# A change to a kernel

A Trainium2 kernel in raw Bass. Each change is traced through the code before it is run; then its result is given, and at the end why.

## The inputs

From the reference program:

~~~python
D_MODEL = 1024
BATCH = 1
SEQ = 1024
DEPTH = 1
MIX_WIDTH = D_MODEL
ATT_WIDTH = MIX_WIDTH // 2
RWKV_WIDTH = MIX_WIDTH - ATT_WIDTH
HD_ATT = 64
H_ATT = ATT_WIDTH // HD_ATT
HD_RWKV = 64
H_RWKV = RWKV_WIDTH // HD_RWKV
Q_LORA = 256
KV_LATENT = 128
IDX_HEADS = 8
IDX_DIM = 64
TOPK_MAX = 256
Q_BLOCK = 128
NUM_BUCKETS = 32
MAX_DISTANCE = 128
DECAY_LORA = 64
AAA_LORA = 64
GATE_LORA = 160
GN_EPS = 64e-5
ATT_COLS = Q_LORA + KV_LATENT + IDX_DIM + IDX_HEADS
RWKV_COLS = 3 * RWKV_WIDTH + DECAY_LORA + AAA_LORA + GATE_LORA
IN_COLS = ATT_COLS + RWKV_COLS
D_FF = -(-8 * D_MODEL // 768) * 256
NORM_EPS = 1e-6
CHUNK = 64
CONV_DIM = D_MODEL // 2
CONV_WIDTH = 3
N_HEADS = 8
NOPE_DIM = 64
ROPE_DIM = 32
V_DIM = 64
Q_LORA_2 = 384
KV_LORA = 256
ROPE_THETA = 10000.0
D_FF_2 = 2816
PLE_DIM = 256
EPS = 1e-6
QK_DIM = NOPE_DIM + ROPE_DIM
SPLIT_SIZES = (CONV_DIM, CONV_DIM, CONV_DIM, Q_LORA_2, KV_LORA, ROPE_DIM, D_MODEL, D_MODEL)
_drawn_inputs = setup_inputs
def setup_inputs(seed=0):
    out = dict(first_inputs(seed))
    for name, value in second_inputs(seed + 1).items():
        if name != "x":
            out[name + "_2"] = value
    return out
def setup_inputs(seed=0):
    import zlib
    import numpy as np
    out = dict(_drawn_inputs(seed))
    spreads = {}
    factors = {'ffn_post_norm': 2.845,
     'q_norm': 4.461,
     'kv_norm': 3.725,
     'idx_k_norm': 5.228,
     'w_decay_up': 8.0,
     'a0': 2.678,
     'k_k': 8.0,
     'ln_x_gain': 3.24,
     'ln_x_bias': 7.032,
     'g_q_lat_2': 8.0,
     'g_kv_lat_2': 8.0,
     'b_ffn_conv_2': 7.71}
    for name, (base, spread) in spreads.items():
        noise = np.random.default_rng([zlib.crc32(name.encode()), seed]).standard_normal(out[name].shape)
        drawn = base * np.exp(spread * noise) if base else spread * noise
        out[name] = __import__('jax').numpy.asarray(drawn.astype(out[name].dtype))
    for name, factor in factors.items():
        out[name] = (out[name] * factor).astype(out[name].dtype)
    return out
~~~

## The kernel

This version passes the check below. Parts that the changes do not touch are left out, as marked.

~~~python
import concourse.bass as bass
from concourse import mybir
import numpy as np
F = mybir.dt.float32
BF = mybir.dt.bfloat16
I32 = mybir.dt.int32
FR = mybir.dt.float32r
ALU = mybir.AluOpType
ACT = mybir.ActivationFunctionType
AX = mybir.AxisListType.X
MUL, ADD, SUB, MAX, POW = ALU.mult, ALU.add, ALU.subtract, ALU.max, ALU.pow
T, D, NT = 1024, 1024, 8
# ... lines 13 to 18 left out
SLOT = 2048
# ... lines 20 to 45 left out
    offs, at = {}, 0
# ... lines 47 to 61 left out
    def up(self, event=None, by=1):
        self.n += by
        if event is not None:
            self.marks[event] = self.n
        return self.sem, by
    def mark(self, event):
        self.marks[event] = self.n
    def at(self, event):
        return self.sem, max(self.marks.get(event, 1), 1) if self.counting else self.marks[event]
    def own(self):
        return self.sem, max(self.n, 1)
    counting = True
class Blank:
    def wait_ge(self, *a, **k):
        return self
# ... lines 77 to 81 left out
        self.nc, self.base, self.at, self.end = nc, base, a, b
    def take(self, name, *shape, dt=F):
        n = int(np.prod(shape))
        self.at += -self.at % 8
        assert self.at + n <= self.end, (name, self.at, n, self.end)
        bytes_ = 2 if dt == BF else 4
        v = self.nc.alloc_sbuf_tensor_at(name, [128, n * 4 // bytes_], dt, offset=self.base + 4 * self.at).ap()
        self.at += n
        if len(shape) == 2:
            v = v.rearrange("p (a b) -> p a b", a=shape[0])
        if len(shape) == 3:
            v = v.rearrange("p (a b c) -> p a b c", a=shape[0], b=shape[1])
        return v
# ... lines 95 to 99 left out
    def put(self, key, n=None):
        i = self.count % self.n
        self.count += 1
        before = self.held.get(i)
# ... lines 104 to 109 left out
    def free(self, b):
        signal, event = self.until_[b]
        return signal.at(event)
    def until(self, b, signal, event):
        self.until_[b] = (signal, event)
# ... lines 115 to 122 left out
NSLOT = 5
# ... lines 124 to 126 left out
ROW_LOADS = [("mod", j, q) for j in (0, 1) for q in range(4)] + ["lora a", "lora b", "att a", "att b", ("rkv", 0), ("rkv", 1),
# ... lines 128 to 130 left out
_mods = [("mod", j, q) for j in (3, 4, 2, 5) for q in range(4)]
ROW_STEPS = []
for _c in range(1, 6):
    for _t in range(NT):
        ROW_STEPS.append(("rkv", _c, _t))
        if _c < 5 and _t in (5, 6, 7)[:3 if _c < 4 else 2]:
            ROW_STEPS.append(_mods.pop(0))
ROW_STEPS += _mods
for _s in ROW_STEPS:
# ... lines 140 to 147 stand in the diff
class Plan:
    pass
def layout(nc, I, out):
    K = Plan()
    K.nc, K.I, K.out = nc, I, out
    table, hot, corner, offs = constants()
    K.offs = offs
    base = -(-nc.sbuf_base // 32) * 32
    TOTAL = 53200
    K.W1 = W1 = TOTAL
    K.W0 = W0 = NSLOT * SLOT + 2904
    K.M0 = M0 = W0 + 8192
    K.HI0 = HI0 = W0 + 16384
    K.region = region = lambda a, b: Region(nc, base, a, b)
    K.psum = nc.alloc_psum_tensor("psum", [128, 4096], F).ap()
    K.T, K.V, K.S, K.G = Signal(nc, "tensor_done"), Signal(nc, "vector_done"), Signal(nc, "scalar_done"), Signal(nc, "pool_done")
    K.D = {}
# ... lines 165 to 170 left out
    K.slots = [region(i * SLOT, (i + 1) * SLOT).take("slot", SLOT) for i in range(NSLOT)]
    K.raws = [region(i * 1024, (i + 1) * 1024).take("raw", 1024) for i in range(4)]
# ... lines 173 to 175 left out
    K.wpairs = [pair(HI0 + 8192 + i * 2048, "wcut", 1024) for i in range(3)]
    K.xpairs = [pair(HI0 + (22528, 14336, 15360, 16384)[i], "xcut", 512) for i in range(4)]
    gl = region(NSLOT * SLOT, W0)
    K.ident, K.cols, K.CF, K.nhalf, K.cst = [gl.take(n, w) for n, w in (
        ("ident", 128), ("cols", 112), ("CF", 176), ("nhalf", 64), ("cst", 16))]
    K.AB = gl.take("AB", 6, 8)
    K.st = gl.take("st", 64)
    K.GB, K.GB2 = gl.take("GB", 1024), gl.take("GBB", 1024)
    K.m8 = gl.take("m8", 8)
    K.C, at = {}, 0
    for n, w in VECTORS:
        K.C[n] = at
        at += w // 128
    K.table = lambda n: I["c_table"][:, offs[n][0]:offs[n][0] + offs[n][1]]
    K.x1d = nc.dram_tensor("x_one", [1024, 1024], F).ap()
    K.x2d = nc.dram_tensor("x_two", [1024, 1024], F).ap()
# ... lines 192 to 203 stand in the diff
    def latents(a):
# ... lines 205 to 211 stand in the diff
    K.rl = [r.take("rl", 1024) for _ in range(2)]
# ... lines 213 to 224 stand in the diff
    K.front_at = ph.at + -ph.at % 8
    K.sig, K.aa, K.Pi, K.kk, K.Pm, K.tmp = [ph.take(n, 512) for n in ("sig", "aa", "Pi", "kk", "Pm", "tmp")]
    K.Pes = [ph.take("Pe", 512) for _ in range(3)]
    def five(reg, name, n):
        return [reg.take(name, 2, 512).rearrange("p a (w q n) -> p a w q n", w=2, q=4) for _ in range(n)]
    def heads(reg, name, n):
        return [reg.take(name, 2, 4, 64) for _ in range(n)]
    K.MK, K.XX, K.RR = five(ph, "MK", 2), five(ph, "XX", 2), five(ph, "RR", 3)
    K.TX, K.T1, K.LV = heads(ph, "TX", 2), heads(ph, "T1", 2), heads(spare, "LV", 2)
    K.PCs, K.sm, K.bon = ph.take("PC", 4, 8), ph.take("sm", 6, 8), ph.take("bon", 5, 8)
    K.aT, K.bT, K.kT = [spare.take(n, 4, 128) for n in ("aT", "bT", "kT")]
    K.rT = [spare.take("rT", 4, 128) for _ in range(3)]
    K.UT, K.Z = heads(spare, "UT", 2), heads(spare, "Z", 2)
    K.H, K.SA = spare.take("state", 4, 64), spare.take("SA", 2, 4, 64)
    K.Y, K.ysq = spare.take("Y", 512), spare.take("ysq", 512)
    K.gt = K.ysq
    K.vb, K.bt, K.kn = [[(mlow if i < (3, 3, 2)[k] else spare).take(n, 512) for i in range(4)] for k, n in enumerate(("vrow", "brow", "krow"))]
    K.ones = spare.take("ones", 128)
    K.tmy = lo.take("tmy", 512)
    mb = offs["cum"][0]
    K.mask = lambda n: K.mk[:, offs[n][0] - mb:offs[n][0] - mb + offs[n][1]]
    K.id64 = K.mask("id64")
    K.mk_src = I["c_table"][:, mb:mb + MASKS]
    r = region(W0, M0)
    K.back = r.take("spill", 4096)
    K.cqT2, K.ckv2, K.ckvT2 = latents(K.back)
    K.wuk, K.wuv, K.wukT = r.take("wuk", 8, 64), r.take("wuv", 8, 64), r.take("wukT", 4, 128)
    r, last = region(HI0 + 4224, W1), region(4 * SLOT, 5 * SLOT)
    K.qa = [r.take("qa", 1024) for _ in range(2)]
    K.qT1 = r.take("qTa", 1024)
    K.Lg = [r.take("Lg", 1024) for _ in range(2)]
    K.idbf, K.s1 = r.take("idbf", 64, dt=BF), r.take("sa", 4, 8)
    assert r.at <= K.front_at
    r.skip(K.front_at - r.at)
    K.Mh = [r.take("Mh", 1024) for _ in range(2)]
    assert r.at <= K.front_at + 6 * 512
    K.ya = r.take("ya", 8, 512)
# ... lines 262 to 264 left out
    K.pT = [r.take("pT", 8, 128) for _ in range(2)] + [last.take("pT", 8, 128), e.take("pT", 8, 128)]
    K.oT = [r.take("oT", 128) for _ in range(4)]
    K.kmem = lambda name, a, dt=F: region(a, a + 8192).take(name, 8, 1024, dt=dt)
    K.y = K.kmem("y", HI0)
    K.yw = K.kmem("yw", W0)
    K.hTa = K.kmem("hTa", HI0 + 14336)
    K.hi, K.lo = K.kmem("hT_hi", HI0, FR), K.kmem("hT_lo", HI0 + 14336, FR)
    K.f0 = region(W0, W0 + 16384).take("fS", 16, 1024)
    K.f1 = region(4096, 10240).take("fS", 6, 1024)
    K.xbufs = [[region(a + i * 1024, a + i * 1024 + 1024).take("xrow", 1024) for i in range(4)] for a in (4096, HI0 + 18432)]
    K.sqs = [region(a, a + 1024).take("sqq", 1024) for a in (8192, HI0 + 17408)]
    K.hT2 = K.kmem("hTb", W0 + 8192)
    K.hT4 = K.kmem("hTd", W0)
    H0 = W0 + 16384
    lo, r = region(W0, M0), region(H0, W1)
    K.obT, K.qlT, K.kpe = lo.take("obT", 4, 1024), lo.take("qlT", 3, 1024), lo.take("kpe", 8, 32)
    K.kvlT, K.trig = r.take("kvlT", 2, 1024), r.take("trig", 2, 128)
    P8 = r.at
    K.lat, K.sq2 = r.take("lat", 8, 672), r.take("sqb", 8, 384)
    K.pos_i, K.pos_f, K.pos, K.invf = r.take("posi", 128), r.take("posf", 128), r.take("pos", 8), r.take("invf", 16)
    K.ang, K.nn, K.rr = r.take("ang", 128), r.take("nn", 128), r.take("rr", 128)
    r = region(P8, W1)
    K.qkb, K.Vv = r.take("qkb", 8, 384), r.take("Vv", 8, 256)
    K.qT, K.kT2, K.crn = r.take("qT", 4, 1024), r.take("kTb", 4, 1024), r.take("crn", 1024)
    K.ro = region(r.at, W1).take("ro", 4, 512)
    last = region(4 * SLOT, 5 * SLOT)
    K.Lg2 = [r.take("Lgb", 1024) for _ in range(3)] + [last.take("Lgb", 1024)]
    K.pT2 = [r.take("pTb", 8, 128) for _ in range(3)] + [last.take("pTb", 8, 128)]
    K.s2, K.ob = r.take("sb", 4, 8), r.take("ob", 2, 256)
    K.yaT = region(W0 + 4096, W0 + 8192).take("yaT", 4, 1024)
    r = region(4096, NSLOT * SLOT)
    K.tb = [r.take("tb", 1024) for _ in range(3)]
    K.wo = [[r.take("wo", 4, 128) for _ in range(2)] for _ in range(2)]
    K.tbf = region(HI0 + 22528, HI0 + 23552).take("tb", 1024)
    K.pin = region(4096, 6144).take("pin", 8, 256)
    K.ppT = region(6144, 8192).take("ppT", 2, 1024)
# ... lines 301 to 304 left out
    K.cuts, K.loads, K.turn_bank = 0, 0, {}
    K.ring, K.bank = Ring(NSLOT), Banks((K.D["misc"], "ident"))
def bank(K, b, n=1):
    return K.psum[:, b * 512:(b + n) * 512]
def col(K, name, k=0):
    return K.cols[:, K.C[name] + k:K.C[name] + k + 1]
def ring_load(sp, K, key, src, kt, cols):
    i, before = K.ring.put(key)
# ... lines 313 to 316 left out
def ring_tile(K, key, kt, cols):
    i = K.ring.slot[key]
    return K.slots[i][:, 0:kt * cols].rearrange("p (k c) -> p k c", k=kt), K.D[f"w{i}"]
# ... lines 320 to 329 left out
def proj_sync(sp, K):
    I, D, V = K.I, K.D, K.V
# ... lines 332 to 348 left out
    sp.dma_start(K.oh[0:33, :], I["c_hot"]).then_inc(*D["hot"].up("hot", 16))
    for key in ROW_LOADS:
# ... lines 351 to 365 stand in the diff
        mm = pe.matmul(p[:, 0:n], K.hT[:, k, t * 128:(t + 1) * 128], w[:, k, 0:n], start=k == 0, stop=k == 7, skip_group_check=True)
    return mm
def proj_tensor(pe, K):
    T, V, S, D, B = K.T, K.V, K.S, K.D, K.bank
# ... lines 370 to 376 left out
    for t in range(NT):
# ... lines 378 to 384 left out
        tr.then_inc(*T.up(("xT", t)))
        B.until(b, V, ("xe", t))
# ... lines 387 to 393 stand in the diff
        w, landed = ring_tile(K, key, 8, 256 if key == "lora a" else 32)
        b = 2 + 2 * m
        pe.wait_ge(*landed.at(key))
# ... lines 397 to 399 left out
        for k in range(8):
            for half in range(2):
                h = slice(half * 512, (half + 1) * 512)
                mm = pe.matmul(p[0:M, h], w[:, k, a:a + M], K.hT[:, k, h], start=k == 0, stop=k == 7, skip_group_check=True)
# ... lines 404 to 420 left out
    w, landed = ring_tile(K, ("rkv", 0), 8, 256)
    pe.wait_ge(*landed.at(("rkv", 0)))
    for t in range(NT):
        b = 2 + (4 + t) % 6
        pe.wait_ge(*B.free(b))
        token_group(pe, K, b, w, 256, t).then_inc(*T.up(("rkv", 0, t)))
# ... lines 427 to 429 left out
    for i, o in enumerate(range(0, 1152, 512)):
        n = min(512, 1152 - o)
        pe.wait_ge(*B.free(2 + i))
        mm = pe.matmul(bank(K, 2 + i)[0:8, 0:n], K.relb[0:33, :], K.oh[0:33, o:o + n], start=True, stop=True, skip_group_check=True)
# ... lines 434 to 436 left out
    pe.wait_ge(*V.at("modulation 0"))
    for i, step in enumerate(LAT_STEPS):
        lat_tensor(pe, K, step, 2 + 2 * (i % 2))
        if i % 2:
# ... lines 441 to 448 stand in the diff
    W = (t + 1) * 128
    pe.wait_ge(*V.at(("iq", 2)))
# ... lines 451 to 455 left out
    for o in range(0, W, 512):
        n = min(512, W - o)
        for j in range(2):
            r = slice(64 * j, 64 * j + 64)
            mm = pe.matmul(bank(K, bs[j], 2)[:, o:o + n], K.iqT[r, q, t * 128:(t + 1) * 128], K.ikT[r, o:o + n], start=True, stop=True,
                           skip_group_check=True)
# ... lines 462 to 466 left out
def lat_tensor(pe, K, step, b):
    T, V, S, B = K.T, K.V, K.S, K.bank
# ... lines 469 to 479 left out
    elif step[0] == "iq":
        q = step[1]
        w, landed = ring_tile(K, "idx q", 2, 512)
        if q == 0:
            pe.wait_ge(*landed.at("idx q"))
# ... lines 485 to 496 left out
def row_tensor(pe, K, step, b):
    T, V, S, B = K.T, K.V, K.S, K.bank
    if step[0] == "rkv":
        _, c, t = step
        w, landed = ring_tile(K, ("rkv", c), 8, 256)
        pe.wait_ge(*landed.at(("rkv", c)))
        pe.wait_ge(*B.free(b))
# ... lines 504 to 529 stand in the diff
    v.tensor_copy(K.CF, p[:, 112:288]).then_inc(*V.up("CF"))
    v.wait_ge(*V.at("cols"))
    v.tensor_copy(K.AB[:, 4, :], K.cols[:, K.C["mix2"]:K.C["mix2"] + 8]).then_inc(*V.up())
    v.tensor_copy(K.AB[:, 5, :], K.cols[:, K.C["ffn2"]:K.C["ffn2"] + 8]).then_inc(*V.up())
    v.wait_ge(*S.at("tanh c"))
    v.tensor_scalar(K.th, K.th, 0.5, 0.5, MUL, ADD).then_inc(*V.up())
# ... lines 536 to 542 stand in the diff
            variance(v, K, ("xv", n), K.st[:, n % 3:n % 3 + 1], 1024, 1e-6)
        if 1 <= n <= NT:
            t = n - 1
            v.wait_ge(*G.at(("xr", t)))
            v.tensor_scalar(K.xt[t % 3], K.xt[t % 3], K.st[:, 16 + t % 3:17 + t % 3], None, MUL).then_inc(*V.up(("xn", t)))
        if n >= 2:
            t = n - 2
            v.wait_ge(*T.at(("xT", t)))
# ... lines 551 to 557 stand in the diff
    v.tensor_copy(K.AB[:, 1, :], K.modc[:, 0:8]).then_inc(*V.up("AB"))
    v.wait_ge(*V.own())
    v.wait_ge(*S.at(("xe", 7)))
    for k in (1, 3, 5, 7):
        v.tensor_scalar(K.hT[:, k, :], K.hT[:, k, :], K.AB[:, 0, k:k + 1], K.AB[:, 1, k:k + 1], MUL, ADD).then_inc(*V.up(("hT", k)))
    for m, M in enumerate((128, 128, 32)):
        L, mu = K.lora[0:M, m, :], K.cols[0:M, K.C["mu"] + m:K.C["mu"] + m + 1]
# ... lines 565 to 579 left out
    for j, (a, n, dst) in enumerate(((0, 256, K.att[:, :, 0:256]), (256, 128, K.ckv), (384, 64, K.ikk[:, :, 0:64]))):
# ... lines 581 to 584 left out
        v.tensor_reduce(K.st[:, 0:8], sq[:, :, 0:n], AX, ADD).then_inc(*V.up())
        v.wait_ge(*V.own())
        variance(v, K, ("lv", j), K.st[:, 0:8], n, 1e-6)
        v.wait_ge(*G.at(("lr", j)))
        v.tensor_tensor(dst, x_, b8(K.st[:, 16:24], n), MUL).then_inc(*V.up())
    v.wait_ge(*V.own())
    v.wait_ge(*D["m2"].at("m2"))
    v.tensor_tensor(K.ckv, K.ckv, K.kvB.unsqueeze(1).to_broadcast([128, 8, 128]), MUL).then_inc(*V.up())
    v.tensor_tensor(K.ikk[:, :, 0:64], K.ikk[:, :, 0:64], K.ikB.unsqueeze(1).to_broadcast([128, 8, 64]), MUL).then_inc(*V.up())
    v.wait_ge(*V.own())
    v.tensor_copy(K.ikk[:, :, 64:128], K.ikk[:, :, 0:64]).then_inc(*V.up())
# ... lines 596 to 616 stand in the diff
TILES = list(range(2, NT))
def score_tile(K, t):
    return K.scores[:, MOFF[t]:MOFF[t] + (t + 1) * 128]
def count_rows(v, K, candidates, start):
    V = K.V
    for i, t in enumerate(TILES):
# ... lines 623 to 627 left out
        v.tensor_scalar(out, score_tile(K, t), candidates(i), start(i), ALU.is_ge, ADD, accum_out=K.top[:, 0, i:i + 1]).then_inc(
# ... lines 629 to 631 left out
def best_rows(v, K):
    V, G = K.V, K.G
# ... lines 634 to 687 left out
def lat_vector(v, K, step, b):
    T, V, S = K.T, K.V, K.S
# ... lines 690 to 695 left out
    elif step[0] == "iq":
# ... lines 697 to 699 left out
def score_vector(v, K, t, h):
    V, W = K.V, (t + 1) * 128
    a = score_tile(K, t)
    v.wait_ge(*K.S.at(("score", t, h)))
    if h == 0:
        v.tensor_scalar(a, K.rl[h % 2][:, 0:W], K.iw[:, t, 0:1], None, MUL).then_inc(*V.up(("score", t, h)))
# ... lines 706 to 722 stand in the diff
        v.wait_ge(*T.at(step))
# ... lines 724 to 729 stand in the diff
    s.dma_start(K.ident, K.table("ident")).then_inc(*D["misc"].up("ident", 16))
    for t in range(3):
        s.dma_start(K.xt[t], x_in[t * 128:(t + 1) * 128, :]).then_inc(*D[f"x{t}"].up(t, 16))
    for g, (j, nm) in enumerate(((2, "mix_post_norm"), (5, "ffn_post_norm"))):
        s.dma_start((K.GB, K.GB2)[g], bcast(I["ada_b"][0:1, j * 1024:(j + 1) * 1024], 1024)).then_inc(*D["gb"].up(by=16))
        s.dma_start(K.nrow[:, g, :], bcast(I[nm][0:1, :], 1024)).then_inc(*D["gb"].up("gb", 16))
    s.wait_ge(*V.at("cols"))
    s.activation(K.th, K.cols[:, K.C["c"]:K.C["c"] + 8], ACT.Tanh, scale=0.5).then_inc(*S.up("tanh c"))
    for n in range(NT + 2):
        if n < NT:
# ... lines 740 to 742 left out
            s.activation(K.sq, K.xt[i], ACT.Square, accum_out=K.st[:, i:i + 1]).then_inc(*S.up(("ss", n)))
        if n >= 2:
            t = n - 2
# ... lines 746 to 751 stand in the diff
    s.wait_ge(*S.own())
    s.wait_ge(*V.at(("xe", 7)))
# ... lines 754 to 758 left out
    for m, M in enumerate((128, 128, 32)):
        s.wait_ge(*T.at(("lora", m)))
        s.activation(K.lora[0:M, m, :], bank(K, 2 + 2 * m, 2)[0:M, :], ACT.Copy).then_inc(*S.up(("lora", m)))
# ... lines 762 to 765 left out
    for t in range(NT):
        s.wait_ge(*T.at(("att", 1, t)))
        s.activation(K.att[:, t, 256:456], bank(K, 2 + (2 * t + 1) % 6)[:, 0:200], ACT.Copy).then_inc(*S.up(("att", 1, t)))
    for t in range(NT):
        s.wait_ge(*T.at(("rkv", 0, t)))
        s.activation(K.stage[1][:, t, :], bank(K, 2 + (4 + t) % 6)[:, 0:256], ACT.Copy).then_inc(*S.up(("rkv", 0, t)))
    s.wait_ge(*T.at("bias"))
    for i, o in enumerate(range(0, 1152, 512)):
        n = min(512, 1152 - o)
        s.activation(K.oh[0:8, o:o + n], bank(K, 2 + i)[0:8, 0:n], ACT.Copy).then_inc(*S.up(("bias", i)))
    s.wait_ge(*S.own())
    s.dma_start(K.vbd.ap(), K.oh[0:8, :].unsqueeze(1).to_broadcast([8, 128, 1152])).then_inc(*D["bias"].up("bias", 16))
    for i, step in enumerate(LAT_STEPS):
# ... lines 779 to 786 left out
def lat_scalar(s, K, step, b):
    T, V, S = K.T, K.V, K.S
    p = bank(K, b, 2)
    if step[0] == "turn":
        ts_ = slice(step[1] * 128, (step[1] + 1) * 128)
        s.wait_ge(*T.at(step))
        s.activation(K.ckvT[:, ts_], p[:, 512:640], ACT.Copy).then_inc(*S.up())
        s.activation(K.ikT[:, ts_], p[:, 640:768], ACT.Copy).then_inc(*S.up(step))
    elif step[0] == "iq":
        if step[1] % 2:
            s.wait_ge(*T.at(step))
            s.activation(K.iqT[:, step[1], :], p, ACT.Copy).then_inc(*S.up(step))
def score_scalar(s, K, t, h, b, n):
    W = (t + 1) * 128
    if n >= 2:
        tt, q = SCORES[n // 2 - 1]
        s.wait_ge(*K.V.at(("score", tt, 2 * q + n % 2)))
# ... lines 804 to 816 stand in the diff
def proj_pool(g, K):
    T, V, S, G, D = K.T, K.V, K.S, K.G, K.D
# ... lines 819 to 823 left out
    for t in range(NT):
        power(g, K, ("xr", t), ("xv", t), K.st[:, 16 + t % 3:17 + t % 3], K.st[:, t % 3:t % 3 + 1])
    for j in range(3):
        power(g, K, ("lr", j), ("lv", j), K.st[:, 16:24], K.st[:, 0:8])
    g.wait_ge(*S.at(("rkv", 0, 7)))
    g.dma_start(K.pd[1:1025, 0:256].rearrange("(t p) c -> p t c", p=128), K.stage[1]).then_inc(*D["st1"].up(0, 16))
    for i, step in enumerate(ROW_STEPS):
        if i == ROWS_FIRST:
# ... lines 832 to 834 left out
                g.affine_select(out=a, in_=a, compare_op=ALU.is_ge, fill=FILL, base=0, pattern=[[-1, 128]],
                                channel_multiplier=1).then_inc(*G.up(("masked", t)))
# ... lines 837 to 843 stand in the diff
    for X in (K.T, K.V, K.S, K.G):
# ... lines 845 to 850 stand in the diff
W0_ROW, A0_ROW, KK_ROW, KA_ROW, RK_ROW, GAIN_ROW, BIAS_ROW = range(7)
def rwkv_constants(sp, K):
    I, D, V, S, T = K.I, K.D, K.V, K.S, K.T
# ... lines 854 to 856 left out
    sp.wait_ge(*T.at(("rkv", 5, 7)))
# ... lines 858 to 873 left out
    D = K.D
# ... lines 875 to 878 left out
    I, D, V, S, G, T = K.I, K.D, K.V, K.S, K.G, K.T
# ... lines 880 to 926 left out
    T, V, S, G, B = K.T, K.V, K.S, K.G, K.bank
# ... lines 928 to 971 left out
def free_vector(v, K, t, j):
    T, V, G = K.T, K.V, K.G
# ... lines 974 to 979 left out
    if j == 1:
        v.wait_ge(*T.at(("RR", t)))
        v.tensor_tensor(wide(K.RR[t % 3]), bank(K, b, 2).rearrange("p (m n) -> p m n", n=64),
                        K.mask("iu").unsqueeze(1).to_broadcast([128, 16, 64]), MUL).then_inc(*V.up(("RR", t)))
    if j in (3, 5, 7, 9, 11):
        n = BLOCKS[(j - 3) // 2]
        v.wait_ge(*T.at(("TX", t, n)))
        v.tensor_tensor(K.TX[s], both(K, b)[:, :, 0:256].rearrange("p a (q n) -> p a q n", q=4),
                        K.id64.unsqueeze(1).unsqueeze(1).to_broadcast([128, 2, 4, 64]), ADD).then_inc(*V.up(("TX", t, n)))
def free_scalar(s, K, t, j):
    T, V, S = K.T, K.V, K.S
    i, b = t % 2, 2 * (t % 2)
    X, p = K.XX[i].rearrange("p a b c d -> p a (b c d)"), both(K, b)
    if j == 2:
        s.wait_ge(*T.at(("X0", t)))
        s.activation(K.LV[i].rearrange("p a q n -> p a (q n)"), p[:, :, 0:256], ACT.Copy).then_inc(*S.up())
        s.activation(X[:, :, 0:256], p[:, :, 256:512], ACT.Copy).then_inc(*S.up(("X0", t)))
    if j in (4, 6, 8, 10, 12):
# ... lines 998 to 1000 left out
        s.activation(X[:, :, o:512], p[:, :, o:512], ACT.Copy).then_inc(*S.up(("XX", t, n)))
    if j == 13:
        s.wait_ge(*T.at(("U", t)))
        s.activation(K.Z[i].rearrange("p a q n -> p a (q n)"), p[:, :, 0:256], ACT.Copy).then_inc(*S.up())
        s.activation(K.UT[i].rearrange("p a q n -> p a (q n)"), p[:, :, 256:512], ACT.Copy).then_inc(*S.up(("U", t)))
def free_pool(g, K, t, j):
    T, V, G = K.T, K.V, K.G
# ... lines 1008 to 1020 left out
def state_tensor(pe, K, t, j):
    T, V, S, G, B = K.T, K.V, K.S, K.G, K.bank
    UT, rT, kn, bt, vb, H, SA, RR = K.UT[t % 2], K.rT[t % 3], K.kn[t % 4], K.bt[t % 4], K.vb[t % 4], K.H, K.SA, K.RR[t % 3]
    py, pl = pair(K, 4), bank(K, 6)
    if j in (0, 2):
# ... lines 1026 to 1030 left out
        for q in range(4):
            for par in range(2):
                pe.matmul(py[par][half(c), cols64(q)], rT[half(par), q, half(c)], H[half(par), q, :], start=q == 0, stop=False,
                          skip_group_check=True)
        for q in range(4):
            for par in range(2):
                mm = pe.matmul(py[par][half(c), cols64(q, 256)], UT[half(par), 1 - c, q, :], H[half(par), q, :], start=False, stop=True,
                               skip_group_check=True)
# ... lines 1039 to 1041 left out
        for q in range(4):
            for par in range(2):
                pe.matmul(pl[half(par), cols64(q)], kn[half(c), head(q, par)], vb[half(c), head(q, par)], start=False, stop=False,
                          skip_group_check=True)
    if j in (1, 3):
        c = j // 2
        pe.wait_ge(*V.at(("SA", t, c)))
        for q in range(4):
            for par in range(2):
                mm = pe.matmul(pl[half(par), cols64(q)], bt[half(c), head(q, par)], SA[half(c), par, q, :], start=False, stop=True,
                               skip_group_check=True)
# ... lines 1053 to 1060 left out
    if j == 9:
        pe.wait_ge(*B.free(7))
        pe.matmul(bank(K, 7), K.lora[:, 1, t * 128:(t + 1) * 128], K.wg0, start=True, stop=False, skip_group_check=True)
        pe.matmul(bank(K, 7), K.lora[0:32, 2, t * 128:(t + 1) * 128], K.wg1[0:32, :], start=False, stop=True,
                  skip_group_check=True).then_inc(*T.up(("out gate", t)))
# ... lines 1066 to 1075 left out
    T, V, S, G = K.T, K.V, K.S, K.G
# ... lines 1077 to 1110 left out
def state_scalar(s, K, t, j):
    T, V, S = K.T, K.V, K.S
# ... lines 1113 to 1127 left out
    if j == 11:
        s.wait_ge(*T.at(("yT", t)))
        s.activation(K.mixT[:, 4:8, t * 128:(t + 1) * 128], bank(K, 7).rearrange("p (q n) -> p q n", q=4), ACT.Copy).then_inc(*S.up(("mix", t)))
def state_pool(g, K, t, j):
    T, V, S, G = K.T, K.V, K.S, K.G
# ... lines 1133 to 1146 left out
def front_tensor(pe, K, t, j):
    T, V, S, G, B = K.T, K.V, K.S, K.G, K.bank
    ts_, p = slice(t * 128, (t + 1) * 128), bank(K, 7)
    if j in (0, 1):
# ... lines 1151 to 1153 left out
        pe.matmul(p, K.ones[64 * j:64 * j + 1, :], K.rowB[64 * j:64 * j + 1, j, :], start=False, stop=True, skip_group_check=True).then_inc(
            *T.up(("low", t, j)))
        B.until(7, S, ("low", t, j))
    if j == 2:
        pe.wait_ge(*S.at(("low", t, 0)))
        pe.wait_ge(*B.free(7))
        pe.matmul(p, K.mask("cum"), K.sig, start=True, stop=True, skip_group_check=True).then_inc(*T.up(("cum", t)))
        B.until(7, V, ("Pe", t))
    if j == 3:
        pe.wait_ge(*B.free(7))
        for q in range(4):
            mm = pe.matmul(p[:, q * 2:q * 2 + 2], K.sig[:, q * 128:(q + 1) * 128], K.mask("tot"), start=True, stop=True,
                           skip_group_check=True)
# ... lines 1167 to 1215 left out
def front_scalar(s, K, t, j):
# ... lines 1217 to 1247 left out
    if j in (5, 6):
        for i in range(2 * j - 10, 2 * j - 8):
# ... lines 1250 to 1253 left out
            s.activation(flat4(dst), p, ACT.Copy).then_inc(*S.up(("turned", t, i)))
# ... lines 1255 to 1290 left out
def rwkv_tensor(pe, K):
# ... lines 1292 to 1294 left out
    for _, tiles in rounds_of():
        for t, r in tiles:
            if r >= STATE:
                state_tensor(pe, K, t, r - STATE)
            elif r >= FREE:
                free_tensor(pe, K, t, r - FREE)
            else:
                front_tensor(pe, K, t, r)
# ... lines 1303 to 1309 stand in the diff
            elif r >= FREE:
                free_vector(v, K, t, r - FREE)
            else:
                front_vector(v, K, t, r)
def rwkv_scalar(s, K):
    rwkv_start(s, K)
    for _, tiles in rounds_of():
        for t, r in tiles:
            if r >= STATE:
                state_scalar(s, K, t, r - STATE)
            elif r >= FREE:
# ... lines 1321 to 1347 left out
def att_tensor(pe, K):
# ... lines 1349 to 1360 left out
    for r in range(len(ATT) + 4):
        if r >= 4:
# ... lines 1363 to 1366 left out
            pe.matmul(bank(K, 7)[:, 0:64], K.oT[i], K.wuv[:, h, :], start=True, stop=True, skip_group_check=True).then_inc(*T.up(("out", h, t)))
# ... lines 1368 to 1388 left out
        if r < len(ATT):
# ... lines 1390 to 1395 left out
            for o in range(0, W, 512):
                n = min(512, W - o)
                mm = pe.matmul(p[:, o:o + n], K.qa[h % 2][:, t * 128:(t + 1) * 128], K.ckvT2[:, o:o + n], start=True, stop=t < 2,
                               skip_group_check=True)
# ... lines 1400 to 1416 left out
def query(pe, K, h):
# ... lines 1418 to 1428 left out
    for half in range(2):
# ... lines 1430 to 1432 left out
        pe.matmul(bank(K, 7), K.wukT[64 * par:64 * par + 64, q, :], K.qT1[64 * par:64 * par + 64, hs], start=True, stop=True,
                  skip_group_check=True).then_inc(*T.up(("qa", h) if half else ("qa half", h)))
# ... lines 1435 to 1440 left out
def query_scalar(s, K, h):
    for half in range(2):
        e = ("qa", h) if half else ("qa half", h)
        s.wait_ge(*K.T.at(e))
        s.activation(K.qa[h % 2][:, half * 512:(half + 1) * 512], bank(K, 7), ACT.Copy, scale=0.125).then_inc(*K.S.up(e))
# ... lines 1446 to 1531 left out
def stream_load(sp, K, name, n):
    src, kt, cols = K.streams[name][n]
    N = K.stream_at[name] + n
# ... lines 1535 to 1543 left out
def weight_pair(K, name, n):
    kt, cols = K.streams[name][n][1:]
    return [a[:, 0:kt * cols].rearrange("p (k c) -> p k c", k=kt) for a in K.wpairs[(K.stream_at[name] + n) % 3]]
def cut_weight(v, K, N):
    name, n = K.spec_of[N]
    kt, cols = K.streams[name][n][1:]
    raw = K.raws[N % 4][:, 0:kt * cols]
    hi, lo = [a[:, 0:kt * cols] for a in K.wpairs[N % 3]]
# ... lines 1552 to 1557 left out
def cut_to(v, K, name, n, last=None):
    N = K.stream_at[name] + n
# ... lines 1560 to 1600 left out
def rows_tensor(pe, K, name, parts, late=None):
    T, V, B = K.T, K.V, K.bank
    nf = sum(parts)
    for n in range(2 * nf):
# ... lines 1605 to 1611 left out
        hi, lo = K.xpairs[n % 4]
# ... lines 1613 to 1657 left out
def rows_vector(v, K, name, parts, hook, last=None, late=None):
    T, V, S = K.T, K.V, K.S
    nf = sum(parts)
    for n in range(-2, 2 * nf):
        g, f = divmod(n, nf)
        m = n + 2
        if m < 2 * nf:
            hi, lo = K.xpairs[m % 4]
# ... lines 1666 to 1833 left out
    def at(part):
        def hook(eng, K, g, f):
            if g == g0:
                part(eng, K, K.posts[name], t0, f)
        return hook
# ... lines 1839 to 1957 left out
def lat2_tensor(pe, K):
    T, V, S, D, B = K.T, K.V, K.S, K.D, K.bank
    for i, (o, n) in enumerate(LAT2):
        pe.wait_ge(*D[f"w{i}"].at(("lat2", i)))
        w = whole(K, i, 8, n)
        for t in range(NT):
            b = t
            pe.wait_ge(*B.free(b))
            for k in range(8):
                mm = pe.matmul(bank(K, b)[:, 0:n], K.hT2[:, k, t * 128:(t + 1) * 128], w[:, k, :], start=k == 0, stop=k == 7,
                               skip_group_check=True)
# ... lines 1969 to 2078 left out
def up_tensor(pe, K, key):
# ... lines 2080 to 2083 left out
    for t in range(NT):
        b = t
        pe.wait_ge(*B.free(b))
        for k in range(kt):
            mm = pe.matmul(bank(K, b)[:, 0:n], xT[:, k, t * 128:(t + 1) * 128], w[:, k, :], start=k == 0, stop=k == kt - 1,
                           skip_group_check=True)
# ... lines 2090 to 2156 left out
def att2_tensor(pe, K):
    T, V, S, D, B = K.T, K.V, K.S, K.D, K.bank
    for hh in range(2):
# ... lines 2160 to 2163 left out
        for r in range(len(TILES2) + 5):
# ... lines 2165 to 2171 left out
            if 3 <= r < len(TILES2) + 3:
# ... lines 2173 to 2178 left out
                for b in range(t + 1):
                    mm = pe.matmul(p[:, h * 64:(h + 1) * 64], K.pT2[i][:, b, :], K.Vv[:, b, h * 64:(h + 1) * 64], start=b == 0, stop=b == t,
                                   skip_group_check=True)
# ... lines 2182 to 2193 left out
            if r < len(TILES2):
# ... lines 2195 to 2199 left out
                for o in range(0, W, 512):
                    n = min(512, W - o)
                    mm = pe.matmul(p[:, o:o + n], K.qT[0:96, h, t * 128:(t + 1) * 128], K.kT2[0:96, h, o:o + n], start=True, stop=True,
                                   skip_group_check=True)
# ... lines 2204 to 2622 left out
def kernel(**inputs):
# ... lines 2624 to 2626 left out
    table, hot, corner, _ = constants()
# ... lines 2628 to 2637 left out
~~~

## The check

Each version is built for the chip and then run in the instruction-level simulator with its race detector on. The run must end, and the outputs must be finite and agree with the reference within bounds. A version can fail by a data race, a semaphore race, a deadlock, NaN or inf, wrong values, a read of memory that it has not written, or a refusal by the build. The simulator fills memory that was never written with NaN and refuses most reads of bytes that still belong to an earlier tile. The race detector takes semaphore waits and drains, with what follows from them, as order. Queue order serves between TensorE's matmuls and transposes, except in the row-tile case below; on another engine it does not order a compute instruction's write after an earlier compute instruction's read, whatever the distance. It also counts as data races, when nothing orders them, two engines on one PSUM bank and 32-partition quadrant, reads included; two matmuls from different row tiles of one tiling mode into one bank and quadrant; and two Pool instructions in which different Q7 cores both read or both write the same 16 partitions, the cores being counted from each operand's start partition. A wait on an engine's compute instruction covers its earlier compute instructions. Most reads of SBUF or PSUM bytes last written under another tensor's name are refused, padding included.

## Change 1, to the kernel above

~~~diff
--- before.py
+++ after.py
@@ -140,8 +140,9 @@
     _key = _s[:2] if _s[0] == "rkv" else _s
     if _key not in ROW_LOADS:
         ROW_LOADS.append(_key)
-ROW_BANK = [(6, 7, 0)[sum(s[0] == "rkv" or s[1] in (2, 5) for s in ROW_STEPS[:i]) % 3] for i in range(len(ROW_STEPS))]
+MODS = [s for s in ROW_LOADS if s[0] == "mod"]
 ROWS_FIRST = len(LAT_STEPS) // 2
+ROW_BANK = [6 + i % 2 if i < ROWS_FIRST else 2 + i % 6 for i in range(len(ROW_STEPS))]
 MOFF = {}
 for _t in range(2, NT):
     MOFF[_t] = sum((u + 1) * 128 for u in range(2, _t))
@@ -192,12 +193,13 @@
     K.pd = nc.dram_tensor("p_rows", [1025, 1536], F).ap()
     K.vbd = nc.dram_tensor("bias_rows", [8, 128, 1152], F)
     K.lat_d = nc.dram_tensor("latents", [128, 4096], F).ap()
-    scr = region(W1 - 3752, W1)
+    scr = region(W1 - 3440, W1)
     K.rows, K.rowsF = scr.take("rows", 128), scr.take("rowsF", 2, 128)
-    K.cs, K.csb, K.th = scr.take("cs", 8), scr.take("csb", 8, 128), scr.take("th", 8)
+    K.cs, K.csz, K.th, K.sel = scr.take("cs", 8), scr.take("csz", 8, 32), scr.take("th", 8), scr.take("sel", 128)
+    K.mrow = [scr.take("mrow", 256) for _ in range(2)]
     K.modc, K.nrow, K.relb = scr.take("modc", 48), scr.take("nrow", 2, 1024), scr.take("relb", 8)
     K.hT = region(W0, M0).take("hT", 8, 1024)
-    r = region(M0, W1 - 3752)
+    r = region(M0, W1 - 3440)
     K.xt, K.sq = [r.take("xt", 1024) for _ in range(3)], r.take("sq", 1024)
     K.mixT = region(M0, HI0).take("mixT", 8, 1024)
     K.spill = region(M0, M0 + 4096).take("spill", 4096)
@@ -205,7 +207,7 @@
         return (a[:, 0:2048].rearrange("p (q n) -> p q n", q=2), a[:, 2048:3072].rearrange("p (q n) -> p q n", q=8), a[:, 3072:4096])
     K.cqT, K.ckv, K.ckvT = latents(K.spill)
     K.iqT = region(M0 + 4096, HI0).take("iqT", 4, 1024)
-    r = region(HI0, W1 - 3752)
+    r = region(HI0, W1 - 3440)
     K.scores, K.lora = r.take("scores", 4224), r.take("lora", 3, 1024)
     K.P3 = r.at
     K.stage = [r.take("stage", 8, 256) for _ in range(2)]
@@ -213,12 +215,12 @@
     K.ikT, K.att, K.iw = r.take("ikT", 1024), r.take("att", 8, 456), r.take("iw", 8, 8)
     K.kvB, K.ikB, K.zrow = r.take("kvB", 128), r.take("ikB", 64), r.take("zrow", 12)
     K.oh = r.take("oh", 1152)
-    r = region(K.P3 + 4096, K.P3 + 6144)
+    r = region(M0 + 4096, M0 + 6144)
     K.over, K.tied, K.rank = r.take("over", 512, dt=BF), r.take("tied", 512, dt=BF), r.take("rank", 1024)
     K.maskb = region(HI0, HI0 + 2112).take("maskb", 2112, dt=BF)
-    K.top = scr.take("top", 8, 6)
+    K.top = region(W1 - 48, W1).take("top", 8, 6)
     K.lprev, K.ikk = K.rl[0], K.rl[1].rearrange("p (t n) -> p t n", t=8)
-    lo, ph, spare, mlow = region(W0, M0), region(K.P3, W1), region(0, NSLOT * SLOT), region(M0, M0 + 4096)
+    lo, ph, spare, mlow = region(W0, M0), region(K.P3, W1 - 48), region(0, NSLOT * SLOT), region(M0, M0 + 4096)
     K.muB, K.mx, K.prev, K.rowB = lo.take("muB", 1536), lo.take("mx", 1024), lo.take("prev", 1536), lo.take("rowB", 7, 512)
     MASKS = offs["inv"][0] - offs["cum"][0]
     K.wlo, K.wg0, K.wg1, K.mk = ph.take("wlo", 512), ph.take("wg", 512), ph.take("wg", 512), ph.take("mk", MASKS)
@@ -351,15 +353,43 @@
         ring_load(sp, K, key, *row_weight(K, key))
         if key == ROW_LOADS[-1]:
             rwkv_constants(sp, K)
-def mod_columns(pe, K, key, b):
+def mod_bank(n):
+    return 1 if n < 16 else n % 2
+def mod_rows(pe, K, key):
+    n = MODS.index(key)
+    b = mod_bank(n)
     w, landed = ring_tile(K, key, 8, 256)
     pe.wait_ge(*landed.at(key))
-    for m in range(2):
-        cc = key[1] * 8 + key[2] * 2 + m
-        for k in range(8):
-            mm = pe.matmul(bank(K, b)[:, cc:cc + 1], w[:, k, m * 128:(m + 1) * 128], K.cs[:, k:k + 1], start=k == 0, stop=k == 7,
+    pe.wait_ge(*K.bank.free(b))
+    for i in range(2):
+        for g in range(4):
+            k = 2 * g + i
+            mm = pe.matmul(bank(K, b)[32 * g:32 * g + 32, 0:256], K.csz[:, k, :], w[:, k, :], start=i == 0, stop=i == 1,
                            skip_group_check=True)
     mm.then_inc(*K.T.up(("free", key)))
+    K.bank.until(b, K.S, ("mrow", n))
+def mod_rows_scalar(s, K, key):
+    n = MODS.index(key)
+    s.wait_ge(*K.T.at(("free", key)))
+    if n >= 2:
+        s.wait_ge(*K.T.at(MODS[n - 2]))
+    s.activation(K.mrow[n % 2], bank(K, mod_bank(n))[:, 0:256], ACT.Copy).then_inc(*K.S.up(("mrow", n)))
+def mod_sum(pe, K, key, b):
+    n = MODS.index(key)
+    pe.wait_ge(*K.S.at(("mrow", n)))
+    if key[1] in (2, 5):
+        pe.wait_ge(*K.bank.free(b))
+        mm = pe.matmul(bank(K, b)[:, 0:256], K.sel, K.mrow[n % 2], start=True, stop=True, skip_group_check=True)
+        K.bank.until(b, K.V, key)
+    else:
+        pe.wait_ge(*K.bank.free(0))
+        for m in range(2):
+            cc = key[1] * 8 + key[2] * 2 + m
+            mm = pe.matmul(bank(K, 0)[:, cc:cc + 1], K.mrow[n % 2][:, m * 128:(m + 1) * 128], K.sel[:, 0:1], start=True, stop=True,
+                           skip_group_check=True)
+    mm.then_inc(*K.T.up(key))
+    if n == 15:
+        K.bank.until(0, K.V, "modulation 1")
 def token_group(pe, K, b, w, n, t):
     p = bank(K, b)
     for k in range(8):
@@ -387,7 +417,11 @@
         B.until(b + 1, S, ("xe", t))
         if t == 0:
             pe.wait_ge(*V.at("silu c"))
-        mod_columns(pe, K, ("mod", t // 4, t % 4), 0)
+        mod_rows(pe, K, MODS[t])
+        if t:
+            mod_sum(pe, K, MODS[t - 1], 0)
+    mod_sum(pe, K, MODS[7], 0)
+    B.until(0, V, "modulation 0")
     pe.wait_ge(*V.at(("hT", 7)))
     pe.wait_ge(*S.at(("hT", 6)))
     for m, (key, a, M) in enumerate((("lora a", 0, 128), ("lora a", 128, 128), ("lora b", 0, 32))):
@@ -441,8 +475,11 @@
             row_tensor(pe, K, ROW_STEPS[i // 2], ROW_BANK[i // 2])
     for n, (t, q) in enumerate(SCORES):
         score_tensor(pe, K, t, q, SCORE_BANKS[n % 2])
-    for i in range(ROWS_FIRST, len(ROW_STEPS)):
-        row_tensor(pe, K, ROW_STEPS[i], ROW_BANK[i])
+    for i in range(ROWS_FIRST, len(ROW_STEPS) + 1):
+        if i < len(ROW_STEPS):
+            row_tensor(pe, K, ROW_STEPS[i], ROW_BANK[i])
+        if ROW_STEPS[i - 1][0] == "mod":
+            mod_sum(pe, K, ROW_STEPS[i - 1], ROW_BANK[i - 1])
 SCORE_BANKS = (2, 4), (6, 0)
 def score_tensor(pe, K, t, q, bs):
     T, V, S, B = K.T, K.V, K.S, K.bank
@@ -504,26 +541,20 @@
         token_group(pe, K, b, w, 256, t).then_inc(*T.up(step))
         if t == 7:
             T.mark(("free", ("rkv", c)))
-        B.until(b, S if t % 2 else V, step)
-    elif step[1] in (3, 4):
-        mod_columns(pe, K, step, 1)
-        T.mark(step)
+        B.until(b, S, step)
     else:
-        w, landed = ring_tile(K, step, 8, 256)
-        pe.wait_ge(*landed.at(step))
-        pe.wait_ge(*B.free(b))
-        p = bank(K, b)
-        for k in range(8):
-            mm = pe.matmul(p[:, 0:256], K.csb[:, k, :], w[:, k, :], start=k == 0, stop=k == 7, skip_group_check=True)
-        mm.then_inc(*T.up(step))
-        T.mark(("free", step))
-        B.until(b, V, step)
+        mod_rows(pe, K, step)
 def variance(v, K, dst, ss, n, eps):
     v.tensor_scalar(ss, ss, 1.0 / n, eps, MUL, ADD).then_inc(*K.V.up(dst))
 def proj_vector(v, K):
     T, V, S, G, D, I = K.T, K.V, K.S, K.G, K.D, K.I
     v.memset(K.rows, 0.0).then_inc(*V.up("rows zero"))
     v.memset(K.relb[32:33, :], NEG).then_inc(*V.up("relb"))
+    v.memset(K.csz, 0.0).then_inc(*V.up())
+    v.memset(K.sel, 0.0).then_inc(*V.up())
+    v.wait_ge(*V.own())
+    for g in range(4):
+        v.memset(K.sel[32 * g:32 * g + 1, :], 1.0).then_inc(*V.up())
     v.wait_ge(*T.at("columns"))
     p = bank(K, 1)
     v.tensor_copy(K.cols, p[:, 0:112]).then_inc(*V.up("cols"))
@@ -536,7 +567,7 @@
     v.wait_ge(*V.own())
     v.tensor_tensor(K.cs, K.th, K.cols[:, K.C["c"]:K.C["c"] + 8], MUL).then_inc(*V.up())
     v.wait_ge(*V.own())
-    v.tensor_copy(K.csb, K.cs.unsqueeze(2).to_broadcast([128, 8, 128])).then_inc(*V.up("silu c"))
+    v.tensor_copy(K.csz[:, :, 0:1], K.cs.unsqueeze(2)).then_inc(*V.up("silu c"))
     for n in range(NT + 2):
         if n < NT:
             v.wait_ge(*S.at(("ss", n)))
@@ -551,7 +582,7 @@
             v.tensor_copy(K.hT[:, 0:4, t * 128:(t + 1) * 128],
                           bank(K, 2 + 2 * (t % 3)).rearrange("p (k n) -> p k n", k=4)).then_inc(*V.up(("xe", t)))
     ab = K.cols[:, K.C["ada_b"]:K.C["ada_b"] + 48]
-    v.wait_ge(*T.at(("free", ("mod", 1, 3))))
+    v.wait_ge(*T.at(("mod", 1, 3)))
     v.tensor_tensor(K.modc[:, 0:16], bank(K, 0)[:, 0:16], ab[:, 0:16], ADD).then_inc(*V.up("modulation 0"))
     v.wait_ge(*V.own())
     v.scalar_tensor_tensor(K.AB[:, 0, :], K.modc[:, 8:16], 1.0, K.cols[:, K.C["mix_pre"]:K.C["mix_pre"] + 8], ADD, MUL).then_inc(*V.up())
@@ -596,21 +627,15 @@
     v.tensor_scalar(K.iw, K.att[:, :, 448:456], float(8 ** -0.5 * 64 ** -0.5), None, MUL).then_inc(*V.up("latents"))
     for i, step in enumerate(LAT_STEPS):
         lat_vector(v, K, step, 2 + 2 * (i % 2))
-        if i % 2:
-            row_vector(v, K, ROW_STEPS[i // 2], ROW_BANK[i // 2])
     for t, q in SCORES:
         score_vector(v, K, t, 2 * q)
         score_vector(v, K, t, 2 * q + 1)
-    best = best_rows(v, K)
-    for i in range(ROWS_FIRST, len(ROW_STEPS)):
-        for _ in range(5):
-            next(best, None)
-        row_vector(v, K, ROW_STEPS[i], ROW_BANK[i])
-        if ROW_STEPS[i] == ("mod", 4, 3):
-            v.wait_ge(*T.at(("mod", 4, 3)))
-            v.tensor_tensor(K.modc[:, 24:40], bank(K, 1)[:, 24:40], ab[:, 24:40], ADD).then_inc(*V.up("modulation 1"))
-    for _ in best:
-        pass
+    K.best = best_rows(v, K)
+    for i in range(ROWS_FIRST, len(ROW_STEPS) + 1):
+        for _ in range(3 if ROW_STEPS[i - 1][0] == "rkv" else 2):
+            next(K.best)
+        if ROW_STEPS[i - 1][0] == "mod":
+            mod_vector(v, K, ROW_STEPS[i - 1], ROW_BANK[i - 1])
     v.wait_ge(*V.at("modulation 1"))
     v.scalar_tensor_tensor(K.AB[:, 2, :], K.modc[:, 32:40], 1.0, K.cols[:, K.C["ffn_pre"]:K.C["ffn_pre"] + 8], ADD, MUL).then_inc(*V.up())
     v.tensor_copy(K.AB[:, 3, :], K.modc[:, 24:32]).then_inc(*V.up())
@@ -706,17 +731,9 @@
     else:
         v.wait_ge(*V.at(("score", t, h - 1)))
         v.scalar_tensor_tensor(a, K.rl[h % 2][:, 0:W], K.iw[:, t, h:h + 1], a, MUL, ADD).then_inc(*V.up(("score", t, h)))
-def row_vector(v, K, step, b):
+def mod_vector(v, K, step, b):
     T, V, D = K.T, K.V, K.D
-    if step[0] == "rkv":
-        _, c, t = step
-        if t % 2 == 0:
-            i = 1 - c % 2
-            if c >= 2:
-                v.wait_ge(*D[f"st{i}"].at(c - 2))
-            v.wait_ge(*T.at(step))
-            v.tensor_copy(K.stage[i][:, t, :], bank(K, b)[:, 0:256]).then_inc(*V.up(step))
-    elif step[1] in (2, 5):
+    if step[1] in (2, 5):
         gi = 0 if step[1] == 2 else 1
         dst = (K.GB, K.GB2)[gi][:, step[2] * 256:(step[2] + 1) * 256]
         v.wait_ge(*D["gb"].at("gb"))
@@ -724,6 +741,9 @@
         v.tensor_tensor(dst, bank(K, b)[:, 0:256], dst, ADD).then_inc(*V.up(step))
         v.wait_ge(*V.own())
         v.tensor_tensor(dst, dst, K.nrow[:, gi, step[2] * 256:(step[2] + 1) * 256], MUL).then_inc(*V.up())
+    elif step == ("mod", 4, 3):
+        v.wait_ge(*T.at(step))
+        v.tensor_tensor(K.modc[:, 24:40], bank(K, 0)[:, 24:40], K.cols[:, K.C["ada_b"] + 24:K.C["ada_b"] + 40], ADD).then_inc(*V.up("modulation 1"))
 def proj_scalar(s, K):
     T, V, S, D, I = K.T, K.V, K.S, K.D, K.I
     x_in = I["x"][0]
@@ -746,6 +766,7 @@
             s.wait_ge(*T.at(("xT", t)))
             s.activation(K.hT[:, 4:8, t * 128:(t + 1) * 128], bank(K, 3 + 2 * (t % 3)).rearrange("p (k n) -> p k n", k=4),
                          ACT.Copy).then_inc(*S.up(("xe", t)))
+            mod_rows_scalar(s, K, MODS[t])
             if t + 3 < NT:
                 s.dma_start(K.xt[t % 3], x_in[(t + 3) * 128:(t + 4) * 128, :]).then_inc(*D[f"x{t % 3}"].up(t + 3, 16))
     s.wait_ge(*V.at("AB"))
@@ -804,13 +825,14 @@
     s.wait_ge(*K.T.at(("score", t, h)))
     s.activation(K.rl[h % 2][:, 0:W], bank(K, b, 2)[:, 0:W], ACT.Relu).then_inc(*K.S.up(("score", t, h)))
 def row_scalar(s, K, step, b):
-    if step[0] == "rkv" and step[2] % 2:
-        _, c, t = step
-        i = 1 - c % 2
-        if c >= 2:
-            s.wait_ge(*K.D[f"st{i}"].at(c - 2))
-        s.wait_ge(*K.T.at(step))
-        s.activation(K.stage[i][:, t, :], bank(K, b)[:, 0:256], ACT.Copy).then_inc(*K.S.up(step))
+    if step[0] == "mod":
+        return mod_rows_scalar(s, K, step)
+    _, c, t = step
+    i = 1 - c % 2
+    if c >= 2:
+        s.wait_ge(*K.D[f"st{i}"].at(c - 2))
+    s.wait_ge(*K.T.at(step))
+    s.activation(K.stage[i][:, t, :], bank(K, b)[:, 0:256], ACT.Copy).then_inc(*K.S.up(step))
 def power(g, K, event, until, dst, src):
     g.wait_ge(*K.V.at(until))
     g.tensor_tensor(dst, src, K.nhalf[:, 0:src.shape[1]], POW).then_inc(*K.G.up(event))
@@ -837,7 +859,6 @@
         if step[0] == "rkv" and step[2] == 7:
             c = step[1]
             g.wait_ge(*S.at(("rkv", c, 7)))
-            g.wait_ge(*V.at(("rkv", c, 6)))
             g.dma_start(K.pd[1:1025, c * 256:(c + 1) * 256].rearrange("(t p) c -> p t c", p=128),
                         K.stage[1 - c % 2]).then_inc(*D[f"st{1 - c % 2}"].up(c, 16))
 def fence(eng, K, stage):
@@ -845,6 +866,7 @@
         eng.wait_ge(*X.at(("end", stage)))
 BLOCKS = (2, 4, 8, 16, 32)
 STEP, LAST = 7, 33
+BEST_ROUNDS = 30
 def rounds_of():
     for g in range(STEP * (NT - 1) + LAST):
         yield g, [(t, g - STEP * t) for t in range(NT) if 0 <= g - STEP * t < LAST]
@@ -1303,7 +1325,13 @@
 def rwkv_vector(v, K):
     rwkv_start(v, K)
     v.memset(K.H, 0.0).then_inc(*K.V.up(("H", 0, 0)))
-    for _, tiles in rounds_of():
+    for g, tiles in rounds_of():
+        if g < BEST_ROUNDS:
+            for _ in range(3):
+                next(K.best, None)
+        if g == BEST_ROUNDS:
+            for _ in K.best:
+                pass
         for t, r in tiles:
             if r >= STATE:
                 state_vector(v, K, t, r - STATE)
~~~

### Trace

1. Hunks in order.
   - `MODS` and a new `ROW_BANK` (6/7 early, then `2 + i % 6`).
   - `scr` shrinks to 3440 words: `csb` becomes `csz`; `sel` and `mrow` are added; `top` gets its own region.
   - `over`, `tied` and `rank` move to `M0+4096`; `ph` ends at `W1-48`.
   - `mod_columns` is replaced by `mod_rows` (banks 0/1), `mod_rows_scalar` and `mod_sum`.
   - The PE, V and S loops follow. ScalarE takes all rkv evacuations, and Pool loses its wait on V.
   - `K.best` carries on into the first 30 rwkv rounds.

2. Numbering. `ROW_LOADS` starts with j=0,1 (n 0..7). `_mods` pops j=3,4 (n 8..15), then j=2,5 (n 16..23). Loops c=1..3 pop three each and c=4 pops two, so 11 are inside and five are at the tail. There are 40+16=56 steps. The last trip has i=56 and `ROW_STEPS[55]` is ("mod",5,3), so the final `mod_sum` is issued; `if i < len(ROW_STEPS)` guards the index.

3. Arithmetic of `mod_rows`. Group g takes k=2g, then 2g+1, into partitions 32g..32g+31 with a [128,32] stationary whose only nonzero column is 0. Does `start` in one group wipe another? The Trainium skill's PSUM page makes the zero region bank × written quadrant, and each g has its own quadrant. These are column tiles over full rows, so the row-tile rule is not met. Row 32g holds a partial sum; the other rows hold written zeros, not stale data. `sel` has ones in rows 0, 32, 64 and 96, so `sel.T @ mrow` broadcasts the total. `mrow[:, m*128:...]` against `sel[:, 0:1]` gives the column form. Both are right.

4. New operands' first writes. `csz` and `sel` are zeroed, `V.own()` is waited on, and then the rows of ones are written at legal starts 0/32/64/96. The column copy into `csz` signals "silu c", which PE awaits at t=0. That wait also covers the earlier `sel` memsets and the "CF" read of bank 1. `mrow` is fully written by the 128-partition, 256-column copy before use.

5. First loop, deadlock question. At t=0 PE does rows(0). At t=1 it does transposes, then rows(1), which waits on mrow 0, then sum(0). ScalarE issues mrow 0 in its n=2 trip, after Square(2), which needs only x loads, and after xT(0), already on PE. Middle: rows(4) waits on mrow 3, in ScalarE trip 5, which needs xT(3) and T of sum(1), both earlier on PE. Last: `mod_sum(MODS[7])` after the loop waits on mrow 7, in ScalarE trip 9, which needs sum(5). No backward edge appears, since `n - 2` matches the two `mrow` slots.

6. "modulation 0". V now waits on T ("mod",1,3), the eighth sum, instead of the rows. `B.until(0, V, "modulation 0")` is set after it, so later users of bank 0 have a reader to wait for. Each column matmul with `start` clears bits, not data, so columns 0..15 survive.

7. Row phase banks. With twelve LAT steps (eight turns and four iq, as the visible indexing suggests), ROWS_FIRST is 6; the early rows use 6 and 7 beside LAT's 2..5. Afterwards i=6 is ("mod",3,0) on bank 1, i=7 is rkv on bank 3, i=8 is a mod, and so on. Scores use pairs (2,4),(6,0), two banks each. Are banks 1, 3 and 5 marked after the scores? The `until` lines of `score_tensor` are left out. Both `mod_rows` and `row_tensor` do wait on `B.free`, where the old column path took bank 1 with no free wait at all. No fault shows in print.

8. Banks 0/1 later. n=8..15 put rows in 1 and sums in 0; sum(15) sets `until(0, V, "modulation 1")`. rows(16) takes bank 0 after that and waits for it. `mod_vector` for ("mod",4,3) waits on T step and reads columns 24..39, all written by then. For j=2,5 the sum goes to `ROW_BANK[i-1]` with `until(b, V, key)`; that bank's next user in `ROW_STEPS`, if there is one, is six steps on and waits. Tail: rows(20), sum(19), rows(21) waiting on mrow 19. It closes.

9. Removed waits. Every rkv `until` is now S. Pool's remaining `S.at(("rkv", c, 7))` covers all eight stage copies, since ScalarE now makes them all and a wait covers its earlier ones. The guard `st{i}` at c-2 stays in `row_scalar`. Whether the left-out part of `rwkv_constants` names a V rkv event cannot be seen.

10. Space in `scr`: 128+256+8+256+8+128+512+48+2048+8 = 3400 of 3440. `relb` sits at `W1-48` to `W1-40`, and `top` starts at `W1-48`: an overlap of eight words. Harm? `relb` is last read by the bias matmul. `top` is written by `best_rows`, after V waited on S score, which waited on T score, later than T "bias" on PE. Reads of `top` in the printed count follow its `accum_out` write. The overlap is ordered. The HI0 region totals about 19536 of 20232. `ph` needs 15480 plus `MASKS` out of 16328; `MASKS` is left out, so 848 words must hold it and the total cannot be formed.

11. `best` in rwkv rounds. Its visible buffers are `scores`/`maskb` at HI0..HI0+4224, `top` at the end, and `over`/`tied`/`rank` at M0+4096..M0+6144. `ph` starts at P3 = HI0+7296 and ends below `top`; `mlow` stops at M0+4096. The old place, inside `rl`, would have collided with `ph`; the new one replaces `iqT`, whose PE reads precede the scores V waited on.

12. But `mixT[:, 4:8, ...]` covers M0+4096 upward and is written by ScalarE at state j=11. When? LAST is 33, so with j=11 the final round STATE is 21 and tile 0 writes at round 32. V drains `best` at the head of round 30. ScalarE waits on T ("yT",0), which comes after the gate matmul at j=9 (round 30) and the vector work on it. Those lines are left out, but a V operation from round 30 or later would carry the order. The 30 fits this bound.

13. `next(K.best)` without default: steps 5..55 give 35·3 + 16·2 = 137 draws, where the old loop allowed 250 and then drained. The generator's length is left out; the 90 further draws planned suggest more than 137 exist.

14. Weighing. No printed line yields a fault. The riskiest new access is `over`/`rank` under `mixT` while `best` runs, closed by `if g == BEST_ROUNDS` draining before round 30. Residual risks are the unseen `until` lines, `MASKS`, and waits on V rkv events. The forecast is a pass, with a data race as the likeliest alternative.

Verdict before the run: it passes the check (chance of passing: 73 in 100).

### Result

The version passed the check. It also gave the right result on a Trainium2 chip.

## Why change 1 passed

A near version failed with a data race:

~~~text
PsumBankConflict: PSUM bank conflict (core 0): Activation READ(psum) and the earlier PE WRITE(psum) both use PSUM bank 1, partitions 0-31, and nothing orders them: the earlier instruction is PE instruction #32 and engine Activation is only synchronized with PE instructions through #19.
Prior Instruction I-1238 :  PE Matmult out=[dt.float32@psum_set+768:[[4096, 32], [1, 256]]] in=[dt.float32@slot_50_set+256:[[2048, 128], [1, 256]], dt.float32@csz_85_set+32:[[256, 128], [1, 32]]] start_tensor_calc=False stop_tensor_calc=True tile_size=(128, 32) tile_position=(0, 0) 
[cut]
~~~

From that version to this one:

~~~diff
--- before.py
+++ after.py
@@ -354,19 +354,19 @@
         if key == ROW_LOADS[-1]:
             rwkv_constants(sp, K)
+def mod_bank(n):
+    return 1 if n < 16 else n % 2
 def mod_rows(pe, K, key):
     n = MODS.index(key)
+    b = mod_bank(n)
     w, landed = ring_tile(K, key, 8, 256)
     pe.wait_ge(*landed.at(key))
-    pe.wait_ge(*K.bank.free(1))
-    if n >= 2:
-        pe.wait_ge(*K.S.at(("mrow", n - 2)))
+    pe.wait_ge(*K.bank.free(b))
     for i in range(2):
         for g in range(4):
             k = 2 * g + i
-            mm = pe.matmul(bank(K, 1)[32 * g:32 * g + 32, n % 2 * 256:n % 2 * 256 + 256], K.csz[:, k, :], w[:, k, :], start=i == 0, stop=i == 1,
+            mm = pe.matmul(bank(K, b)[32 * g:32 * g + 32, 0:256], K.csz[:, k, :], w[:, k, :], start=i == 0, stop=i == 1,
                            skip_group_check=True)
     mm.then_inc(*K.T.up(("free", key)))
-    if n == 7:
-        K.bank.until(1, K.S, ("mrow", n))
+    K.bank.until(b, K.S, ("mrow", n))
 def mod_rows_scalar(s, K, key):
     n = MODS.index(key)
@@ -374,5 +374,5 @@
     if n >= 2:
         s.wait_ge(*K.T.at(MODS[n - 2]))
-    s.activation(K.mrow[n % 2], bank(K, 1)[:, n % 2 * 256:n % 2 * 256 + 256], ACT.Copy).then_inc(*K.S.up(("mrow", n)))
+    s.activation(K.mrow[n % 2], bank(K, mod_bank(n))[:, 0:256], ACT.Copy).then_inc(*K.S.up(("mrow", n)))
 def mod_sum(pe, K, key, b):
     n = MODS.index(key)
@@ -389,4 +389,6 @@
                            skip_group_check=True)
     mm.then_inc(*K.T.up(key))
+    if n == 15:
+        K.bank.until(0, K.V, "modulation 1")
 def token_group(pe, K, b, w, n, t):
     p = bank(K, b)
~~~

The easiest place to break is the bank that holds the partial rows: ScalarE copies row set n out of it while TensorE is ready to write set n+1. `mod_rows` first runs `pe.wait_ge(*K.bank.free(b))`, and after its matmuls sets `K.bank.until(b, K.S, ("mrow", n))`. Sets 0 to 15 all use bank 1, so each set waits for the previous copy. From 16 on, `n % 2` alternates the banks, and each set waits for the last marked read of its own bank: for set 16 that is VectorE's "modulation 1", for the later ones a ScalarE copy.

The near version put the two sets in the two halves of bank 1. Beside `K.bank.free(1)` it waited only on `("mrow", n - 2)`, and it set `until` for bank 1 only at n == 7. Set n could therefore write one half while ScalarE read the other. Its message shows this: a write at `psum_set+768`, the second half of bank 1, with `csz` at +32, so k = 1, g = 0 of an odd set. Activation was synchronized only through PE #19, the write is #32. The pair is likely the copy of set 0 and the rows of set 1; the message does not name the set.

The deciding rule is in the message and on the PSUM skill page: two engines collide by bank and 32-partition quadrant, disjoint columns included.

The trace in hindsight. Step 5 decided it, with "rows(1), which waits on mrow 0", though it was read as a deadlock question; step 7 noted that `mod_rows` waits on `B.free`. Neither said that this wait stops a collision inside bank 1, and step 14 ranked `over`/`rank` under `mixT` as riskiest, so the main risk was closed only in passing. The recounts hold: 3400 of 3440, 15480 with 848 left, 137 draws.

Steps 7, 9, 10, 12 and 13 rest in part on left-out lines: the size of `LAT_STEPS`, the score `until` lines, V events in `rwkv_constants`, `MASKS`, `STATE` and the yT waits, the generator's length. The pass settles that none of these fails here.

To carry over. When a change double-buffers matmul output for another engine to copy, check that the two buffers lie in different PSUM banks or quadrants, or that each write waits for the last read of that bank; separate columns of one bank do not serve.
